# A change to a kernel

A Trainium2 kernel in raw Bass. Each change is traced through the code before it is run; then its result is given, and at the end why.

## The inputs

From the reference program:

~~~python
D_MODEL = 1024
BATCH = 1
SEQ = 1024
DEPTH = 1
BRANCH_WIDTH = D_MODEL // 2
N_BRANCHES = 4
CHUNK = 64
CONV_WIDTH = 4
NORM_EPS = 1e-6
HGRN_HEADS = 4
HGRN_EXPAND = BRANCH_WIDTH // HGRN_HEADS
HGRN_FDIM = HGRN_HEADS * HGRN_EXPAND
HGRN_VDIM = BRANCH_WIDTH
HGRN_VHEAD = HGRN_VDIM // HGRN_HEADS
SSD_DINNER = BRANCH_WIDTH
SSD_HEADDIM = 64
SSD_HEADS = SSD_DINNER // SSD_HEADDIM
SSD_GROUPS = 2
SSD_HPG = SSD_HEADS // SSD_GROUPS
SSD_STATE = 64
SSD_CONV_DIM = SSD_DINNER + 2 * SSD_GROUPS * SSD_STATE
GLA_HEADS = 4
GLA_KDIM = BRANCH_WIDTH // 2
GLA_VDIM = BRANCH_WIDTH
GLA_HEAD_K = GLA_KDIM // GLA_HEADS
GLA_HEAD_V = GLA_VDIM // GLA_HEADS
GLA_GATE_RANK = 16
GLA_GATE_NORMALIZER = 16.0
LRU_WIDTH = BRANCH_WIDTH
LRU_BLOCKS = 8
LRU_BLOCK = LRU_WIDTH // LRU_BLOCKS
LRU_C = 8.0
D_FF = ((8 * D_MODEL // 3 + 255) // 256) * 256
D_IN = sum(IN_SPLITS)
F32 = jnp.float32
_first_inputs = first_inputs
_narrow_inputs = first_inputs
DEPTH_2 = 2
D_HEAD = 64
GRID_W = 64
def setup_inputs(seed=0):
    out = dict(first_inputs(seed))
    for name, value in second_inputs(seed + 1).items():
        if name != "x":
            out[name + "_2"] = value
    return out
def setup_inputs(seed=0):
    import zlib
    import numpy as np
    out = dict(_drawn_inputs(seed))
    spreads = {}
    factors = {'gla_gate_b': 3.336,
     'lru_ba': 8.0,
     'lru_bx': 5.877,
     'norm_e_2': 3.571,
     'gq_a_2': 8.0,
     'gk_a_2': 8.0,
     'rpb_a_2': 4.7,
     'gq_b_2': 8.0,
     'gk_b_2': 8.0,
     'g_cq_2': 8.0,
     'g_ckv_2': 7.996,
     'gq_c_2': 8.0,
     'gk_c_2': 8.0,
     'gq_d_2': 21.64,
     'lam_q1_2': 16.159,
     'lam_k1_2': 34.712,
     'lam_k2_2': 42.564,
     'gk_d_2': 8.0,
     'g_sub_d_2': 8.0}
    for name, (base, spread) in spreads.items():
        noise = np.random.default_rng([zlib.crc32(name.encode()), seed]).standard_normal(out[name].shape)
        drawn = base * np.exp(spread * noise) if base else spread * noise
        out[name] = __import__('jax').numpy.asarray(drawn.astype(out[name].dtype))
    for name, factor in factors.items():
        out[name] = (out[name] * factor).astype(out[name].dtype)
    return out
~~~

## The kernel

This version passes the check below. Parts that the changes do not touch are left out, as marked.

~~~python
from contextlib import ExitStack
import itertools
import math
import numpy as np
import concourse.bass as bass
from concourse import mybir
F32 = mybir.dt.float32
F32R = mybir.dt.float32r
I32 = mybir.dt.int32
ALU = mybir.AluOpType
ACT = mybir.ActivationFunctionType
AX = mybir.AxisListType
# ... lines 13 to 32 left out
for _name, _n in [("nmix", 8), ("nffn", 8), ("nf", 8), ("ne", 8), ("no", 8), ("hnw", 1), ("gnw", 1),
                  ("scw", 24), ("scb", 6), ("lcw", 16), ("lcb", 4), ("ba", 4), ("bx", 4), ("lam", 4),
                  ("gb", 2), ("sd", 4), ("snw", 4), ("dtb", 1), ("alog", 1), ("gqa", 1), ("gka", 1),
# ... lines 36 to 39 left out
NPAR = _at
# ... lines 41 to 46 left out
CW = {n: CE + 8 + i * 70 for i, n in enumerate(["w64", "w96", "w128", "w256", "w1024", "weps"])}
NCST = CE + 8 + len(CW) * 70
def build(nc, a):
    with ExitStack() as ctx:
# ... lines 51 to 141 left out
        s_bias_in = sem("bias_in")
# ... lines 143 to 155 left out
        def A(i):
            return AR[:, i, :]
        def R(i):
            return ARR[i // 4][:, i % 4, :]
        def par(name, j=0, p=P):
            c = PC[name] + j
            return PAR[0:p, c:c + 1]
# ... lines 163 to 188 left out
        KREADY = []
# ... lines 190 to 201 left out
        def weave(main, side):
            main, side = iter(main), iter(side)
            for _ in main:
                next(side, None)
            for _ in side:
                pass
        def pause(steps):
            for _ in range(steps):
                yield
        def chain(steps, *preps):
            for prep in preps:
                n = 0
                for _ in prep:
                    n += 1
                    yield
                assert n <= steps
                for _ in range(steps - n):
                    yield
# ... lines 220 to 225 left out
        def _(pe):
# ... lines 227 to 232 left out
            def weight(src, n, m=P, kp=P, nk=8, dup=False):
                w = nw[0]
                nw[0] += 1
                loads.append((src, n, m, kp, nk, dup))
# ... lines 237 to 247 left out
            def two_after_norm(jobs, norm):
                t = norm_turn(norm)
                places = []
                for name, src in jobs:
# ... lines 252 to 254 left out
                    splits.append(("weight", w, P, 8))
                    nsplit[0] += 1
                    places.append((pt, n, w % 4))
                pe.wait_ge(s_wsplit, nsplit[0])
                splits.append(("norm", norm))
# ... lines 260 to 284 left out
            def split_gemm(name, src, nk, hi, lo, ready=None):
# ... lines 286 to 288 left out
                splits.append(("weight", w, P, nk))
# ... lines 290 to 305 left out
            def xgemm(name, src, m=P, dup=False):
# ... lines 307 to 309 left out
                splits.append(("weight", w, m, 8))
# ... lines 311 to 313 left out
            def xhalves(name, src):
# ... lines 315 to 317 left out
                splits.append(("weight", w, P, 8))
# ... lines 319 to 412 left out
            for g in range(2):
                pt, n = opn(("CB", g))
                pe.wait_ge(freed[n % 4], n // 4)
                banks.append((pt, n))
# ... lines 417 to 485 left out
            for u in range(6):
# ... lines 487 to 501 left out
                for l in range(-1, NLEV):
# ... lines 503 to 508 left out
                    for hh in range(nh if l < 0 else 1):
                        pt, n = opn(("P", u, l, hh))
                        pe.wait_ge(freed[n % 4], n // 4)
                        banks.append((pt, n))
# ... lines 513 to 633 left out
            def run(iters, jobs, first=None, ready={}):
# ... lines 635 to 639 left out
                for k, (ws, _) in enumerate(jobs):
                    for src, nk in ws:
                        body.append((src, n0 + k, nk))
                loads.append(("run", iters, nj, body))
# ... lines 644 to 683 left out
            for b in range(4):
# ... lines 685 to 689 left out
                for i in range(KD):
                    loads.append(("gate", 8 * b + i))
# ... lines 692 to 723 left out
            cnt = {"hn": 0, "hq": 0, "rope": 0, "unit": 0, "prob": 0}
# ... lines 725 to 730 left out
                    mm = pe.matmul(pt[0:m, h * 512:h * 512 + 512], mat, x[0:m, h * 512:h * 512 + 512],
                                   start=True, stop=True)
                mm.then_inc(filled[n % 4], 1)
            def hn(name, kind, srcs, m=P):
                pe.wait_ge(freed[bank(name)], turn(name))
                sums(("hn", cnt["hn"]), kind, srcs, m)
                cnt["hn"] += 1
            def hb(heads=1):
                spread(("hb", cnt["hn"] - 1), A(23), heads)
                return ("hb", cnt["hn"] - 1)
            def hq(name, kind, m=P):
                pe.wait_ge(freed[bank(name)], turn(name))
                pt, n = opn(("hq", cnt["hq"]))
                cnt["hq"] += 1
                pe.wait_ge(freed[n % 4], n // 4)
                for t in range(NT):
                    mm = pe.matmul(pt[:, 2 * t:2 * t + 2], A(22)[0:m, t * P:t * P + P],
                                   CST[0:m, CW[kind] + 6:CW[kind] + 8], start=True, stop=True)
                mm.then_inc(filled[n % 4], 1)
            def prep_a0():
                two_after_norm([(("qa", 0), cols(wie, EQA)), (("ka", 0), cols(wie, EKA))], 3)
                spread(("norm_fb",), A(19))
                xgemm(("va", 0), cols(wie, EVA))
                hn(("qa", 0), "w64", [A(22)])
                xgemm(("ga", 0), cols(wie, EG))
                hb(2)
                hn(("ka", 0), "w64", [A(28)])
                pe.wait_ge(freed[bank(("va", 0))], turn(("va", 0)))
                transposes(("vat", 0), A(27))
                KREADY.append(hb(2))
                yield
            def prep_a(p):
                yield
                half = xhalves(("qa", p), cols(wie, EQA + p * P))
                next(half)
                yield
                next(half)
                yield
                yield
                yield
                hn(("qa", p), "w64", [A(22)])
                half = xhalves(("ka", p), cols(wie, EKA + p * P))
                next(half)
                yield
                next(half)
                yield
# ... lines 777 to 793 stand in the diff
                next(half)
                yield
                yield
            def prep_b0():
                yield
                half = xhalves(("kb",), cols(wie, EKB))
                next(half)
                yield
                next(half)
                yield
                yield
                yield
                hn(("kb",), "w64", [A(22)])
                half = xhalves(("vb",), cols(wie, EVB))
                next(half)
                yield
                next(half)
                yield
                key = hb(2)
                yield
                pe.wait_ge(freed[bank(("vb",))], turn(("vb",)))
                transposes(("vbt",), A(27))
                yield
                rope(key, cm("pB"), A(6))
                yield
                yield
                yield
                yield
                half = xhalves(("qb", 0), cols(wie, EQB))
                next(half)
                yield
                next(half)
                yield
                yield
                yield
                rope(("qb", 0), cm("pB"), A(8))
                hq(("qb", 0), "w64")
                half = xhalves(("gb", 0), cols(wie, EG + 512))
                next(half)
                yield
                next(half)
                yield
            def prep_b(p):
                xgemm(("qb", p), cols(wie, EQB + p * P))
                yield
                rope(("qb", p), cm("pB"), A(8 + p % 2))
                hq(("qb", p), "w64")
                xgemm(("gb", p), cols(wie, EG + 512 + p * P))
                yield
            def prep_c0():
# ... lines 844 to 846 left out
                hn(("cq", 1), "w256", [A(22), A(24)])
                xgemm(("kpe",), cols(wio, OKPE, 32), m=32)
                hb()
                hn(("ckv",), "w128", [A(16)])
                last = hb()
                pe.wait_ge(freed[bank(last)], turn(last))
                yield
            def prep_c(h):
# ... lines 855 to 866 left out
                hn(("kc", h), "w96", [A(22)], 96)
                yield
                CREADY.append(hb())
# ... lines 870 to 873 left out
            def prep_d(h):
                xgemm(("qd", h), cols(wio, OQD + h * P))
                yield
                hq(("qd", h), "w64")
                xgemm(("kd", h), cols(wio, OKD + h * P))
                yield
                hn(("kd", h), "w64", [A(22)])
                yield
                DREADY.append(hb(2))
# ... lines 883 to 940 left out
            def att_a():
                def ready(p):
                    pe.wait_ge(freed[bank(KREADY[p])], turn(KREADY[p]))
                    pe.wait_ge(s_vs_in, 32 * (p + 1))
                return attend_windows(ready)
# ... lines 946 to 1071 left out
            weave(prep_a0(), ())
            weave(att_a(), itertools.chain(chain(16, prep_a(1), prep_a(2), prep_a(3)), prep_b0()))
            weave(att_b(), itertools.chain(chain(8, prep_b(1), prep_b(2), prep_b(3)), pause(2),
                                           heads_out("wout_e_half", woe, 0, 0)))
            weave(heads_out("wout_e", woe, 0, 4), ())
# ... lines 1077 to 1083 left out
            weave(prep_c0(), ())
            weave(prep_c(0), ())
            weave(prep_c(1), ())
            weave(att_c(), itertools.chain(chain(4, *[prep_c(h) for h in range(2, 8)]), chain(8, prep_d(0))))
            half = heads_out("wout_o_half", woo, KD, 0)
            weave(att_d(), itertools.chain(chain(8, *[prep_d(h) for h in range(1, 4)]), pause(4), itertools.islice(half, 5),
                                           pause(1), itertools.islice(half, 1), pause(3), half))
            weave(heads_out("wout_o", woo, KD, 4), ())
# ... lines 1092 to 1102 left out
        def _(sp):
            sp.dma_start(CST[:, :], a["cst"]).then_inc(s_cst_in, 16)
            sp.dma_start(PAR[:, :], a["par"]).then_inc(s_cst_in, 16)
# ... lines 1106 to 1126 left out
            for e in loads:
# ... lines 1128 to 1162 left out
                else:
# ... lines 1164 to 1168 left out
                    users.append(n)
                    w += 1
        @block.scalar
        def _(act):
# ... lines 1173 to 1192 left out
            def square(i, k):
                if k >= 3:
                    act.wait_ge(s_sumsq, norm_turn(i) * (KD - 1) + k - 2)
                act.activation(A(26 + k % 2) if k else A(28), H[:, k, :], ACT.Square,
                               scale=par("nf", k) if i == 3 else 1.0).then_inc(s_nsq, 1)
# ... lines 1198 to 1231 left out
            act.activation(SM[0:8, 0:1], par("alog", 0, 8), ACT.Exp).then_inc(s_nega, 1)
# ... lines 1233 to 1254 left out
            act.activation(A(0)[0:8, :], PS[bank(("dt",))][0:8, :], ACT.Identity, bias=par("dtb", 0, 8))\
# ... lines 1256 to 1376 left out
            for u in range(6):
# ... lines 1378 to 1383 left out
                if u >= 4:
                    act.wait_ge(filled[bank(("gz", u))], turn(("gz", u)))
                    act.activation(A(18), PS[bank(("gz", u))][:, :], ACT.Identity, bias=par("gb", u - 4))\
# ... lines 1387 to 1447 left out
            for k in range(4):
# ... lines 1449 to 1454 left out
                act.activation(A(18), PS[bank(("lr", k))][:, :], other(ACT.Sigmoid), bias=par("ba", k))\
# ... lines 1456 to 1458 left out
                act.activation(A(19), PS[bank(("li", k))][:, :], other(ACT.Sigmoid), bias=par("bx", k))\
# ... lines 1460 to 1514 left out
            cnt = {"hn": 0, "hq": 0, "unit": 0, "s": 0, "vs": 0}
# ... lines 1516 to 1530 left out
            def root(name=None):
                act.wait_ge(s_newton, done[s_seed.name])
                if name is None:
                    name = ("hn", cnt["hn"])
                    cnt["hn"] += 1
                seeds(name, A(23))
# ... lines 1537 to 1543 left out
                act.wait_ge(filled[bank(name)], turn(name))
                act.activation(y, PS[bank(name)][:, 0:16], ACT.Ln, bias=epsc).then_inc(s_act_step, 1)
                act.wait_ge(s_act_step, tick(s_act_step))
                act.activation(y, y, ACT.Exp, scale=-0.5).then_inc(s_qseed, 1)
                act.wait_ge(s_qseed, tick(s_qseed))
            def to_sbuf(name):
                act.wait_ge(filled[bank(name)], turn(name))
                act.activation(A(27), PS[bank(name)][:, :], ACT.Copy).then_inc(freed[bank(name)], 1)
                act.wait_ge(freed[bank(name)], turn(name))
            def to_tokens(name, dst):
                act.wait_ge(filled[bank(name)], turn(name))
                act.activation(dst, PS[bank(name)][:, :], ACT.Copy).then_inc(freed[bank(name)], 1)
                act.wait_ge(freed[bank(name)], turn(name))
            def bias(p):
                act.dma_start(A(25 + p % 2)[:, 0:960], a["rpb"][p]).then_inc(s_bias_in, 16)
                for m in range(0, P, 64):
                    act.dma_start(A(4 + p % 2)[m:m + 64, 0:960], a["rpb"][p][64 - m:P - m]).then_inc(s_bias_in, 16)
            def shifted(p):
                to_tokens(("vat", p), A(12 + p % 2))
                v, vs = tt(A(12 + p % 2)), tt(A(18 + p % 2))
                act.dma_start(vs[0:64, 0:7, :], v[64:128, 0:7, :]).then_inc(s_vs_in, 16)
                act.dma_start(vs[64:128, 0:7, :], v[0:64, 1:8, :]).then_inc(s_vs_in, 16)
            def prep_a0():
                bias(0)
                raw(("qa", 0), A(8), A(22))
                raw(("ka", 0), A(10), A(28))
                to_sbuf(("va", 0))
                root()
                gate(("ga", 0), A(14))
                root()
                shifted(0)
                yield
            def prep_a(p):
                if p >= 2:
                    act.wait_ge(s_negmax, 8 * (p - 1))
                bias(p)
                yield
                yield
                raw(("qa", p), A(8 + p % 2), A(22))
                yield
                yield
                yield
                root()
                yield
                raw(("ka", p), A(10 + p % 2), A(22))
# ... lines 1589 to 1598 stand in the diff
                yield
                if p >= 2:
                    last = ("O", 8 * (p - 1) - 1)
                    act.wait_ge(freed[bank(last)], turn(last))
                gate(("ga", p), A(14 + p % 2))
                yield
                yield
            def tables(which):
                act.dma_start(A(25), a["rope"][2 * which]).then_inc(s_tab_in, 16)
                act.dma_start(A(26), a["rope"][2 * which + 1]).then_inc(s_tab_in, 16)
            def gate(name, dst):
                act.wait_ge(filled[bank(name)], turn(name))
                act.activation(dst, PS[bank(name)][:, :], other(ACT.Silu)).then_inc(freed[bank(name)], 1)
                act.wait_ge(freed[bank(name)], turn(name))
                logs()
            def prep_b0():
                act.wait_ge(s_negmax, 24)
                act.dma_start(A(25), a["rope"][0]).then_inc(s_tab_in, 16)
                act.dma_start(A(28), a["rope"][1]).then_inc(s_tab_in, 16)
                yield
                yield
                raw(("kb",), A(6), A(22))
                yield
                yield
                yield
                root()
                yield
                to_sbuf(("vb",))
                yield
                yield
                to_tokens(("vbt",), A(12))
                yield
                yield
                yield
                act.wait_ge(s_rope_tmp, 1)
                key_twice(10, 0)
                yield
                yield
                yield
                raw(("qb", 0), A(8), A(22), gain=par("gqb"))
                yield
                yield
                yield
                qroot()
                yield
                act.wait_ge(freed[bank(("O", 23))], turn(("O", 23)))
                gate(("gb", 0), A(14))
                yield
# ... lines 1647 to 1650 left out
            def prep_b(p):
                raw(("qb", p), A(8 + p % 2), A(22), gain=par("gqb"))
# ... lines 1653 to 1658 left out
            def prep_c0():
# ... lines 1660 to 1669 left out
                root()
# ... lines 1671 to 1681 left out
                root()
# ... lines 1683 to 1686 left out
            def prep_c(h):
# ... lines 1688 to 1691 left out
                raw(("qc", h), A(CQ[h % 4]), A(22), 96, par("gqc", 0, 96), (A(27), (64,), 16, s_rot_in[0]))
# ... lines 1693 to 1702 left out
                act.activation(kt[0:64, :], t[0:64, :], ACT.Copy, scale=par("gkc", 0, 64)).then_inc(s_act_step, 1)
# ... lines 1704 to 1712 left out
                root()
# ... lines 1714 to 1718 left out
            def prep_d(h):
# ... lines 1720 to 1723 left out
                raw(("qd", h), A(8 + h % 2), A(22), gain=par("gqd"), turned=(A(27), (0, 64), 8, s_rot_in[0]))
                yield
                qroot()
                raw(("kd", h), A(10 + h % 2), A(22), gain=par("gkd"), turned=(A(28), (0, 64), 8, s_rot_in[1]))
                yield
                root()
# ... lines 1730 to 1746 left out
            def att_a():
                for s in range(32 + LAG + 1):
                    if LAG <= s < 32 + LAG:
                        copy_turned(s - LAG)
                    yield
                    if s < 32:
                        cnt["s"] += 1
                        act.wait_ge(s_negmax, cnt["s"])
                        for rr in range(2):
                            c = 2 * (s % 2) + rr
                            x = A(16 + s % 2)[:, rr * 512:rr * 512 + 512]
                            done_one = s_pexp if rr else s_act_step
                            act.activation(x, x, ACT.Exp, bias=SM[:, 20 + c:21 + c], accum_out=SM[:, 24 + c:25 + c])\
                                .then_inc(done_one, 1)
                            act.wait_ge(done_one, tick(done_one))
                    yield
                cnt["unit"] += 32
# ... lines 1764 to 1814 left out
            def att_d():
                base = cnt["unit"]
                for s, _ in enumerate(attend(32)):
                    yield
                    if s >= 8 and s % 8 == POST:
# ... lines 1820 to 1824 left out
                        root(("odn", h))
            weave(prep_a0(), ())
            weave(att_a(), itertools.chain(chain(16, prep_a(1), prep_a(2), prep_a(3)), prep_b0()))
# ... lines 1828 to 1841 left out
            weave(att_b(), itertools.chain(chain(8, prep_b(1), prep_b(2)), prep_b(3), high_e()))
# ... lines 1843 to 1850 left out
            weave(prep_c0(), ())
            weave(prep_c(0), ())
            weave(prep_c(1), ())
            weave(att_c(), itertools.chain(chain(4, *[prep_c(h) for h in range(2, 8)]), chain(8, prep_d(0))))
# ... lines 1855 to 1865 left out
            weave(att_d(), itertools.chain(chain(8, *[prep_d(h) for h in range(1, 4)]), high_o()))
# ... lines 1867 to 1876 left out
        def _(v):
# ... lines 1878 to 1914 left out
            def norm(i, w):
# ... lines 1916 to 1918 left out
                for k in range(KD):
                    STT(A(8 + k), H[:, k, :], par(w, k), rb[:, :], ALU.mult, ALU.mult).then_inc(s_normed, 1)
# ... lines 1921 to 1939 left out
            def conv(src, dst, w, nf, fi, b):
                TS(dst, src, par(w, 3 * nf + fi), par(b, fi), ALU.mult, ALU.add).then_inc(s_dve_step, 1)
                v.wait_ge(s_dve_step, tick(s_dve_step))
                for s in (1, 2, 3):
                    STT(dst[:, s:L], src[:, 0:L - s], par(w, (3 - s) * nf + fi), dst[:, s:L], ALU.mult, ALU.add).then_inc((s_conv if s == 3 else s_dve_step), 1)
# ... lines 1945 to 2066 left out
            def ssd_scale(g):
                rb = spread(("ynb", g))
                for j in (2 * g, 2 * g + 1):
                    STT(A(4 + j), A(8 + j), par("snw", j), rb[:, :], ALU.mult, ALU.mult).then_inc(s_ys, 1)
                    v.wait_ge(s_ys, tick(s_ys))
                free(("ynb", g))
            for k in range(-1, 4):
# ... lines 2074 to 2084 left out
                STT(A(8 + k), A(8 + k), par("sd", k), PS[bank(("y", k))][:, :], ALU.mult, ALU.add)\
# ... lines 2086 to 2095 left out
            for u in range(6):
# ... lines 2097 to 2185 left out
                for hh in range(nh):
                    newton(("on", u, hh), A(22))
                    ob = ("onb", u, hh)
                    STT(A(24), A(24), par("hnw" if u < 4 else "gnw"), spread(ob)[:, :], ALU.mult, ALU.mult)\
# ... lines 2190 to 2279 left out
            cnt = {"hn": 0, "hq": 0, "unit": 0, "rope": 0}
# ... lines 2281 to 2283 left out
            v.wait_ge(s_lam_e, tick(s_lam_e))
            def hn():
                newton(("hn", cnt["hn"]), A(23))
                cnt["hn"] += 1
            def hb(x, g, m=P):
                name = ("hb", cnt["hn"] - 1)
                STT(x[0:m, :], x[0:m, :], g[0:m], spread(name)[0:m, :], ALU.mult, ALU.mult).then_inc(freed[bank(name)], 1)
                v.wait_ge(freed[bank(name)], turn(name))
            def hq(rs, scale):
                name = ("hq", cnt["hq"])
                cnt["hq"] += 1
                v.wait_ge(s_qseed, cnt["hq"])
                y, z = A(23)[:, 512:528], A(23)[:, 528:544]
                STT(z, PS[bank(name)][:, 0:16], EPS, y, ALU.add, ALU.mult).then_inc(freed[bank(name)], 1)
                v.wait_ge(freed[bank(name)], turn(name))
                STT(z, z, -0.5, y, ALU.mult, ALU.mult).then_inc(s_dve_step, 1)
                v.wait_ge(s_dve_step, tick(s_dve_step))
                STT(z, z, 1.5, y, ALU.add, ALU.mult).then_inc(s_qnewton, 1)
                v.wait_ge(s_qnewton, tick(s_qnewton))
                TS(rs, z, scale).then_inc(s_dve_step, 1)
                v.wait_ge(s_dve_step, tick(s_dve_step))
            def rope(x, m=P):
                i = cnt["rope"]
                cnt["rope"] += 1
                v.wait_ge(filled[bank(("rope", i))], turn(("rope", i)))
                t = PS[bank(("rope", i))]
                TT(A(27)[0:m, :], t[0:m, :], A(28)[0:m, :], ALU.mult)\
                    .then_inc(freed[bank(("rope", i))], 1)
                v.wait_ge(freed[bank(("rope", i))], turn(("rope", i)))
                TT(x[0:m, :], x[0:m, :], A(25)[0:m, :], ALU.mult).then_inc(s_dve_step, 1)
                v.wait_ge(s_dve_step, tick(s_dve_step))
                TT(x[0:m, :], x[0:m, :], A(27)[0:m, :], ALU.add).then_inc(s_rope_tmp, 1)
                v.wait_ge(s_rope_tmp, tick(s_rope_tmp))
            def bias(p):
                v.wait_ge(s_bias_in, 48 * (p + 1))
                for i in (25, 4):
                    b = A(i + p % 2)[:, 0:960].rearrange("p (r c) -> p r c", c=64)
                    m = CST[:, CNB:CNB + 64].rearrange("p (o c) -> p o c", o=1).to_broadcast([P, 15, 64])
                    TT(b, b, m, ALU.add).then_inc(s_dve_step, 1)
                    v.wait_ge(s_dve_step, tick(s_dve_step))
            def prep_a0():
                bias(0)
                hn()
                hb(A(8), par("gqa"))
                hn()
# ... lines 2329 to 2345 stand in the diff
            def rotate(x, tmp, ndma, rows=slice(0, P), i=0):
                turns[i] += 16 * ndma
                v.wait_ge(s_rot_in[i], turns[i])
                TT(tmp[rows, :], tmp[rows, :], A(26)[rows, :], ALU.mult).then_inc(s_dve_step, 1)
                v.wait_ge(s_dve_step, tick(s_dve_step))
                TT(x[rows, :], x[rows, :], A(25)[rows, :], ALU.mult).then_inc(s_dve_step, 1)
                v.wait_ge(s_dve_step, tick(s_dve_step))
                TT(x[rows, :], x[rows, :], tmp[rows, :], ALU.add).then_inc(s_rope_tmp, 1)
                v.wait_ge(s_rope_tmp, tick(s_rope_tmp))
            def kb(x, m=P):
                name = ("hb", cnt["hn"] - 1)
# ... lines 2357 to 2374 stand in the diff
            def prep_b(p):
                yield
                rope(A(8 + p % 2))
                hq(RS[p % 2], 0.125)
                yield
            def prep_c0():
                hn()
                name = ("hb", cnt["hn"] - 1)
                STT(A(18), A(18), par("gcq", 0), spread(name)[:, :], ALU.mult, ALU.mult).then_inc(s_dve_step, 1)
                v.wait_ge(s_dve_step, tick(s_dve_step))
                hb(A(19), par("gcq", 1))
                hn()
                hb(A(28), par("gckv"))
                v.wait_ge(s_tab_in, 64)
                rotate(A(21), A(27), 2, slice(64, 96))
                yield
            def prep_c(h):
                yield
                hq(RS[h % 4], 96 ** -0.5)
                rotate(A(CQ[h % 4]), A(27), 2, slice(64, 96))
                yield
                hn()
                yield
                kb(A(CK[h % 4]), 96)
                yield
            def prep_d(h):
                yield
                if h == 0:
                    v.wait_ge(s_tab_in, 96)
                hq(RS[h % 2], 0.125)
                rotate(A(8 + h % 2), A(27), 4)
                yield
                rotate(A(10 + h % 2), A(28), 4, i=1)
                hn()
                yield
                kb(A(10 + h % 2))
                yield
                yield
            def attend(kind, nu, scale, odst, gate, nv, o0):
                base = cnt["unit"]
                nm = 2 if kind == "D" else 1
                for s in range(nu + LAG + 1 + (4 if kind == "D" else 0)):
                    if s < nu:
                        b = base + s
                        mx = SM[:, 34:36]
                        c0 = 2 * (b % 2)
                        for m in range(nm):
                            v.wait_ge(filled[bank(("S", b, m))], turn(("S", b, m)))
                            t = PS[bank(("S", b, m))]
                            if kind == "A":
                                if b >= 2:
                                    v.wait_ge(filled[bank(("T", b - 2))], turn(("T", b - 2)))
                                p = (b // 8)
                                for rr in range(2):
                                    r = 2 * (b % 8) + rr
                                    off = min(max(r - 4, 0), 8) - r + 7
                                    step = STT(A(16 + b % 2)[:, rr * 512:rr * 512 + 512], t[:, rr * 512:rr * 512 + 512],
                                           0.125, A((4 if rr else 25) + p % 2)[:, off * 64:off * 64 + 512], ALU.mult, ALU.add)
                                    if rr:
                                        step.then_inc(freed[bank(("S", b, 0))], 1)
                                        v.wait_ge(freed[bank(("S", b, 0))], turn(("S", b, 0)))
                                    else:
                                        step.then_inc(s_dve_step, 1)
                                        v.wait_ge(s_dve_step, tick(s_dve_step))
                                v.tensor_reduce(mx, A(16 + b % 2).rearrange("p (r c) -> p r c", r=2), AX.X, ALU.max).then_inc(s_dve_step, 1)
                                v.wait_ge(s_dve_step, tick(s_dve_step))
                                TS(SM[:, 20 + c0:22 + c0], mx, -1.0).then_inc(s_negmax, 1)
                                v.wait_ge(s_negmax, tick(s_negmax))
                            else:
                                v.tensor_reduce(mx[:, 0:1], t[:, :], AX.X, ALU.max).then_inc(s_dve_step, 1)
                                v.wait_ge(s_dve_step, tick(s_dve_step))
                                STT(SM[:, 20 + c0 + m:21 + c0 + m], mx[:, 0:1], -1.0, row_scale(kind, s, m), ALU.mult, ALU.mult)\
                                    .then_inc(s_negmax, 1)
                                v.wait_ge(s_negmax, tick(s_negmax))
                    if LAG + 1 <= s < nu + LAG + 1:
                        u = s - LAG - 1
                        b = base + u
                        v.wait_ge(filled[bank(("O", b))], turn(("O", b)))
                        t = PS[bank(("O", b))]
                        oo, od = o0(u), odst(u)
                        q = slice((u % 8) * P, (u % 8) * P + P)
                        if kind == "D":
                            v.tensor_copy(od[:, q], t[:, 0:P])\
                                .then_inc(freed[bank(("O", b))], 1)
                            v.wait_ge(freed[bank(("O", b))], turn(("O", b)))
                        else:
                            gname, g = gate(u)
# ... lines 2462 to 2467 stand in the diff
                            v.wait_ge(s_pexp, b + 1)
                        for m in range(nm):
                            if kind != "A":
                                v.wait_ge(freed[bank(("S", b, m))], turn(("S", b, m)))
                        if s >= 2:
                            v.wait_ge(filled[bank(("T", b - 2))], turn(("T", b - 2)))
                        n2 = 2 if kind in "AD" else 1
                        rc = SM[:, 38:40]
                        pr = A(16 + (b % 2) * nm)
                        v.reciprocal(rc[:, 0:n2], SM[:, 24 + c0:24 + c0 + n2]).then_inc(s_dve_step, 1)
                        v.wait_ge(s_dve_step, tick(s_dve_step))
                        if kind == "A":
                            TS(pr[:, 0:512], pr[:, 0:512], rc[:, 0:1]).then_inc(s_dve_step, 1)
                            v.wait_ge(s_dve_step, tick(s_dve_step))
                            TS(pr[:, 512:L], pr[:, 512:L], rc[:, 1:2]).then_inc(s_probs, 1)
                            v.wait_ge(s_probs, tick(s_probs))
                        elif kind == "D":
                            TT(rc[:, 1:2], rc[:, 1:2], SM[:, 29:30], ALU.mult).then_inc(s_dve_step, 1)
                            v.wait_ge(s_dve_step, tick(s_dve_step))
                            TS(pr, pr, rc[:, 0:1]).then_inc(s_dve_step, 1)
                            v.wait_ge(s_dve_step, tick(s_dve_step))
                            STT(pr, A(17 + (b % 2) * nm), rc[:, 1:2], pr, ALU.mult, ALU.add).then_inc(s_probs, 1)
                            v.wait_ge(s_probs, tick(s_probs))
                        else:
                            TS(pr, pr, rc[:, 0:1]).then_inc(s_probs, 1)
                            v.wait_ge(s_probs, tick(s_probs))
                    yield
                cnt["unit"] += nu
            def att_a():
                return attend("A", 32, 1.0, lambda u: A(u // 8), lambda u: (("ga", u // 8), A(14 + u // 8 % 2)), P,
                              lambda u: 0)
            def attend_pairs(kind, scale, out, gname):
                base = cnt["unit"]
                nu = 32
                for s in range(nu + 2):
                    if s < nu:
                        b = base + s
                        for m in range(2):
                            i = (2 * s + m) % 4
                            v.wait_ge(filled[bank(("S", b, m))], turn(("S", b, m)))
                            v.tensor_reduce(SM[:, 34 + m:35 + m], PS[bank(("S", b, m))][:, :], AX.X, ALU.max)\
                                .then_inc(s_dve_step, 1)
                            v.wait_ge(s_dve_step, tick(s_dve_step))
                            STT(SM[:, 20 + i:21 + i], SM[:, 34 + m:35 + m], -1.0, row_scale(kind, s, m), ALU.mult, ALU.mult)\
                                .then_inc(s_negmax, 1)
                            v.wait_ge(s_negmax, tick(s_negmax))
                    if s >= 2:
                        b, p, u = base + s - 2, (s - 2) // 8, (s - 2) % 8
                        v.wait_ge(filled[bank(("O", b))], turn(("O", b)))
                        g = (gname, p)
                        v.wait_ge(freed[bank(g)], turn(g))
                        q = slice(u * P, u * P + P)
                        TT(out(p)[:, q], PS[bank(("O", b))][:, 0:P], A(14 + p % 2)[:, q], ALU.mult)\
                            .then_inc(freed[bank(("O", b))], 1)
                        v.wait_ge(freed[bank(("O", b))], turn(("O", b)))
                    if s < nu:
                        b = base + s
                        for m in range(2):
                            i = (2 * s + m) % 4
                            v.wait_ge(freed[bank(("S", b, m))], turn(("S", b, m)))
                            v.reciprocal(SM[:, 38 + m:39 + m], SM[:, 24 + i:25 + i]).then_inc(s_dve_step, 1)
                            v.wait_ge(s_dve_step, tick(s_dve_step))
                            TS(PROB[kind][i], PROB[kind][i], SM[:, 38 + m:39 + m]).then_inc(s_probs, 1)
                            v.wait_ge(s_probs, tick(s_probs))
                    yield
                cnt["unit"] += nu
            def att_b():
                return attend_pairs("B", 0.125, lambda p: A(4 + p), "gb")
            def att_c():
                return attend_pairs("C", 96 ** -0.5, lambda p: A(p), "gc")
            def att_d():
                steps = attend("D", 32, 0.125, lambda u: A(4 + u // 8), None, P, lambda u: 0)
                for s, _ in enumerate(steps):
                    yield
                    if s >= 8 and s % 8 == POST:
                        newton(("odn", s // 8 - 1), A(23))
                    if s >= 8 and s % 8 == POST + 1:
                        h = s // 8 - 1
                        ob = ("odb", h)
                        STT(A(4 + h), A(4 + h), SM[:, 28:29], spread(ob)[:, :], ALU.mult, ALU.mult)\
                            .then_inc(freed[bank(ob)], 1)
                        v.wait_ge(freed[bank(ob)], turn(ob))
                        v.wait_ge(freed[bank(("gd", h))], turn(("gd", h)))
# ... lines 2551 to 2557 stand in the diff
                TT(R(k), A(k), XH[:, k, :], ALU.subtract).then_inc(s_elo, 1)
                v.wait_ge(s_elo, tick(s_elo))
            def lows(ks):
                for k in ks:
                    low(k)
                    yield
            def half_in(name, at):
                for k in range(KD):
                    n = (name, k)
                    v.wait_ge(h_in[k], at)
                    if name == "wout_e_half":
                        STT(H[:, k, :], H[:, k, :], par("nf", k), A(24), ALU.mult, ALU.mult).then_inc(s_dve_step, 1)
                        v.wait_ge(s_dve_step, tick(s_dve_step))
                    v.wait_ge(filled[bank(n)], turn(n))
                    TT(H[:, k, :], H[:, k, :], PS[bank(n)][:, :], ALU.add).then_inc(freed[bank(n)], 1)
                    v.wait_ge(freed[bank(n)], turn(n))
                    yield
            half = half_in("wout_e_half", 48)
            weave(att_b(), itertools.chain(chain(8, prep_b(1), prep_b(2)), prep_b(3), lows(range(6)), pause(1), lows([6]),
                                           itertools.islice(half, 7)))
            low(7)
            weave(half, ())
            residual_norm("wout_e", 4)
            norm(4, "no")
            v.wait_ge(freed[bank(("lam",))], turn(("lam",)))
            TT(SM[:, 29:30], SM[:, 33:34], SM[:, 32:33], ALU.subtract).then_inc(s_dve_step, 1)
            v.wait_ge(s_dve_step, tick(s_dve_step))
            TS(SM[:, 29:30], SM[:, 29:30], -LAM_INIT, None, ALU.add).then_inc(s_dve_step, 1)
            v.wait_ge(s_dve_step, tick(s_dve_step))
            TS(SM[:, 28:29], par("gsub"), 1.0 - LAM_INIT).then_inc(s_dve_step, 1)
            v.wait_ge(s_dve_step, tick(s_dve_step))
            weave(prep_c0(), ())
            weave(prep_c(0), ())
            weave(prep_c(1), ())
            weave(att_c(), itertools.chain(chain(4, *[prep_c(h) for h in range(2, 8)]), chain(8, prep_d(0))))
            def together(one, other):
                for _ in zip(one, other):
                    yield
            half = half_in("wout_o_half", 64)
            weave(att_d(), itertools.chain(chain(8, *[prep_d(h) for h in range(1, 4)]), lows(range(4)),
                                           together(lows((4, 5)), half), itertools.islice(half, 1),
                                           together(lows([6]), half), itertools.islice(half, 1),
                                           pause(1), itertools.islice(half, 1), pause(3), itertools.islice(half, 1)))
            low(7)
            weave(half, ())
# ... lines 2603 to 2634 left out
def constants():
# ... lines 2636 to 2642 left out
    cst[:64, CW["w64"] + 6] = 1 / 64.0
    cst[64:, CW["w64"] + 7] = 1 / 64.0
# ... lines 2645 to 2686 left out
def pack(x):
    par = np.zeros((P, NPAR), np.float32)
    def put(name, v):
# ... lines 2690 to 2693 left out
        par[:v.shape[1], c:c + v.shape[0]] = v.T
# ... lines 2695 to 2714 left out
    for k, n in (("gqa", "gq_a_2"), ("gka", "gk_a_2"), ("gqb", "gq_b_2"), ("gkb", "gk_b_2"),
# ... lines 2716 to 2724 left out
    return par
def kernel(**inputs):
    import numpy as _np
    import concourse.bacc as _bacc
    from concourse.bass_utils import run_bass_kernel_spmd as _run
# ... lines 2730 to 2743 left out
    give("par", pack(inputs))
# ... lines 2745 to 2753 left out
~~~

## The check

Each version is built for the chip and then run in the instruction-level simulator with its race detector on. The run must end, and the outputs must be finite and agree with the reference within bounds. A version can fail by a data race, a semaphore race, a deadlock, NaN or inf, wrong values, a read of memory that it has not written, or a refusal by the build. The simulator fills memory that was never written with NaN and refuses most reads of bytes that still belong to an earlier tile.

## Change 1, to the kernel above

~~~diff
--- before.py
+++ after.py
@@ -777,17 +777,17 @@
                 hb(2)
                 yield
                 yield
+                hn(("ka", p), "w64", [A(22)])
                 half = xhalves(("va", p), cols(wie, EVA + p * P))
                 next(half)
                 yield
                 next(half)
                 yield
-                hn(("ka", p), "w64", [A(22)])
+                KREADY.append(hb(2))
                 yield
                 pe.wait_ge(freed[bank(("va", p))], turn(("va", p)))
                 transposes(("vat", p), A(27))
                 yield
-                KREADY.append(hb(2))
                 half = xhalves(("ga", p), cols(wie, EG + p * P))
                 next(half)
                 yield
@@ -1589,10 +1589,10 @@
                 yield
                 yield
                 yield
+                root()
                 yield
                 to_sbuf(("va", p))
                 yield
-                root()
                 yield
                 shifted(p)
                 yield
@@ -2329,19 +2329,17 @@
                 hb(A(10), par("gka"))
                 yield
             def prep_a(p):
-                yield
-                yield
+                yield from pause(5)
                 hn()
                 yield
                 hb(A(8 + p % 2), par("gqa"))
-                yield
+                yield from pause(3)
+                hn()
+                yield
+                hb(A(10 + p % 2), par("gka"))
+                yield from pause(2)
                 bias(p)
-                yield
-                hn()
-                yield
-                hb(A(10 + p % 2), par("gka"))
-                yield
-                yield
+                yield from pause(4)
             turns = [0, 0]
             def rotate(x, tmp, ndma, rows=slice(0, P), i=0):
                 turns[i] += 16 * ndma
@@ -2357,18 +2355,14 @@
                 TT(x[0:m, :], x[0:m, :], spread(name)[0:m, :], ALU.mult).then_inc(freed[bank(name)], 1)
                 v.wait_ge(freed[bank(name)], turn(name))
             def prep_b0():
-                yield
-                yield
+                yield from pause(5)
                 hn()
                 yield
                 hb(A(6), par("gkb"))
-                yield
+                yield from pause(2)
                 v.wait_ge(s_tab_in, 32)
                 rope(A(6))
-                yield
-                yield
-                yield
-                yield
+                yield from pause(9)
                 rope(A(8))
                 hq(RS[0], 0.125)
                 yield
@@ -2462,6 +2456,8 @@
                             v.wait_ge(freed[bank(gname)], turn(gname))
                             TT(od[:, q], t[:, 0:P], g[:, q], ALU.mult).then_inc(freed[bank(("O", b))], 1)
                             v.wait_ge(freed[bank(("O", b))], turn(("O", b)))
+                    if kind == "A":
+                        yield
                     if s < nu:
                         b = base + s
                         if kind == "A":
@@ -2551,7 +2547,7 @@
                         TT(A(4 + h), A(4 + h), A(14 + h % 2), ALU.mult).then_inc(s_od_done, 1)
                         v.wait_ge(s_od_done, tick(s_od_done))
             weave(prep_a0(), ())
-            weave(att_a(), itertools.chain(chain(8, prep_a(1), prep_a(2), prep_a(3)), prep_b0()))
+            weave(att_a(), itertools.chain(chain(16, prep_a(1), prep_a(2), prep_a(3)), prep_b0()))
             def low(k):
                 v.wait_ge(s_ehi, tick_of["ehi"] + 1)
                 tick_of["ehi"] += 1
~~~

### Trace

1. Hunks in order.
 - PE `prep_a(p)`: `hn(("ka", p), ...)` moves ahead of the two `va` half projections. `KREADY.append(hb(2))` moves ahead of the `transposes(("vat", p), A(27))`. This touches the order of PSUM bank turns (`opn`), A(22), A(23) and `freed`/`filled`.
 - ACT `prep_a(p)`: `root()` moves from after `to_sbuf(("va", p))` to before it. It touches A(23), `s_newton` and the seeds.
 - DVE `prep_a(p)`: from 8 side steps to 16, with `hn`, `hb` and `bias` at new steps and `bias(p)` after the second `hb`.
 - DVE `prep_b0`: pauses lengthened.
 - DVE `attend`: for kind "A", a second `yield` between the O product and the probability normalisation.
 - DVE weave: `chain(8, ...)` becomes `chain(16, ...)`.

2. Step counts on DVE `prep_a`: pause 5, then `hn`, yield (6), `hb` q, pause 3 (9), `hn`, yield (10), `hb` k, pause 2 (12), `bias`, pause 4 (16). The assertion `n <= steps` holds at 16. The generator's trailing code after yield 16 is empty. On PE the moved lines add and remove no yield, and likewise on ACT. Counts stay within 16 there as in the starting code.

3. Number of main trips. DVE `attend("A", 32, ...)` runs s from 0 to 32+LAG, which is 33+LAG trips with two yields each: 66+2·LAG. ACT `att_a` runs `range(32 + LAG + 1)` with two yields each, the same count. Side items: 48 for the three `prep_a`, then `prep_b0`. DVE `prep_b0`: 5+1+2+9+1 = 18 yields, total 66. ACT `prep_b0` yields: 2, 3 after raw, 1 after root, 2 after `to_sbuf`, 3 after `to_tokens`, 3 after `key_twice`, 3 after raw, 1 after `qroot`, 1 after gate, with at least 19 in sight. All three engines now run the side at the same rate of two per unit.

4. In `weave`, main runs to its yield first, then one side step. So side segment j follows main segment j. DVE main segment 2s (up to its first yield) holds S reading, negmax and the O product; segment 2s+1 holds the reciprocal and TS. ACT segment 2s holds `copy_turned(s-LAG)`; segment 2s+1 holds the Exp for s.

5. Are the side segments aligned over engines for p=1? Segments counted from 0 within `prep_a`.
 PE: seg 0 empty; seg 1 qa half 0; seg 2 qa half 1; 3 and 4 empty; seg 5: `hn(qa)`, ka half 0; seg 6 ka half 1; then the lines shown as left out (at most a yield) and `hb(2)`.
 By the printed text after `next(half)` and `yield` come lines 777 onward: `hb(2)`, yield, yield, then new `hn(ka)`. So seg 7 is `hb(2)`, seg 8 empty, seg 9: `hn(ka)` and va half 0; seg 10: va half 1; seg 11: `hb(2)` for ka; seg 12: wait va freed and vat transposes; seg 13: ga half 0; seg 14: ga half 1; 15 and the tail.
 ACT: seg 0 bias DMA; seg 2 `raw(qa)`; seg 5 `root()`; seg 6 `raw(ka)`; the hunk begins at line 1589 with three yields: segs 7, 8 empty, seg 9 `root()`; seg 10 `to_sbuf(va)`; seg 11 empty; seg 12 `shifted(p)`; seg 13; seg 14 gate.
 DVE: seg 5 `hn`; seg 6 `hb` q; seg 9 `hn`; seg 10 `hb` k; seg 12 `bias`.

6. Does `raw(ka)` on ACT at seg 6 write A(22) after PE's sums over qa's squares? PE `hn(qa)` is seg 5. ACT `root()` at seg 5 waits for the filled hn bank, so the sums have finished before `raw(ka)`. That closes for A(22).

7. A(23) holds the seeds and Newton result, read by PE `spread` in `hb`. The second `root()` writes A(23) on ACT at seg 9, after PE's `hb` for q at seg 7 has read it. What orders them? `root` first waits `filled[bank(name)]` presumably inside `seeds`, for hn(ka), issued on PE at seg 9, after the `hb` matmuls of seg 7. Matmuls complete in program order per the Trainium skill's TensorE page, so hn(ka)'s fill implies the spread has read A(23). Good.
 `key` naming: PE `hb` uses `cnt["hn"] - 1`: at seg 7 that is qa's, at seg 11 ka's. DVE `hb` uses the same: between its `hn` at 5 and 9 the count is qa's. Matched.

8. The bank order. Each bank turn n uses bank n % 4 and waits `freed[n % 4] >= n // 4`. Order on PE in `prep_a` becomes qa, hn, ka, hb, hn, va, hb, vat, ga, where before it was qa, hn, ka, hb, va, hn, vat, hb, ga. Whether `opn` for these draws from the S/T/O sequence too is in left-out lines; `bank` and `turn` derive from that same order. Each one has to be freed by a consumer before the PE can open four later.

9. Deadlock test at seg 9: PE `hn(ka)` first waits `freed[bank(ka)]`, from ACT `raw(ka)` at seg 6: fine. It opens hn, then `va` half 0. DVE's `hn` (Newton) at seg 9 waits ACT `root` at seg 9, fed by PE seg 9. PE's seg 9 waits come from earlier segments. ACT `root()` waits `s_newton` for the previous Newton, DVE seg 5. PE seg 10 va half 1; ACT seg 10 waits it; DVE `hb` k at seg 10 waits PE seg 11's spread, so DVE runs one segment behind PE. With `hb` q: DVE seg 6 waits for PE seg 7.

10. Does PE reach seg 7 and 11 without DVE progressing beyond seg 6 or 10? Side seg 6 of p=1 is global step 6, and PE main step 7 precedes PE side 7. PE's main order per unit is left out (lines 883 to 940). If PE's main step 7 needed DVE's main step 7, a cycle would form. DVE main step 7 is the odd half of unit s=3: the reciprocal and TS that make `s_probs`. DVE side 6 precedes it in DVE's queue. PE main step 7 may contain transposes `("T", ...)`, which wait on `s_probs`. The transposes trail by LAG units: ACT `copy_turned(s-LAG)` is in main step 2s. For T(3-LAG) with LAG at least 1, the probabilities needed are of unit 2 or lower, in DVE main step 5, before side 6. For T the DVE wait `filled[T(b-2)]` at `b` implies LAG of at most 2, since T(s-LAG) must come by unit s.

11. PE main step 7 could also contain S(4), whose bank must be freed. S banks are freed by DVE's second STT at main step 2s; S(3) is DVE step 6, before side 6. Good, provided S(4)'s bank predecessor is S(3) or older. O(b) is consumed at s = b+LAG+1, DVE main step 2(b+LAG+1). If PE step 7 opens O(3-LAG), an older O(2-LAG) is freed at DVE step 6. All precede DVE side 6. Same parity for seg 10 versus 11: even DVE side step 10 waits for PE main step 11. DVE even steps are complete there, and the odd step 11 supplies only `s_probs` of unit 5, needed by T(5) at later units.

12. For the same question before the change: DVE did both halves in one segment. The new interior yield makes the DVE side work of even j run ahead of the reciprocal of that unit. Could ACT be blocked behind PE behind DVE? ACT side 6, `raw(ka)`, waits PE side 6. ACT main step 7 Exp(3) waits negmax from DVE step 6: fine.

13. Data across the new yield in `attend`. Locals: `b` is recomputed as `base + s`. `c0` is set in the first `if s < nu` and unchanged by the O part. `t` is not used afterwards. `n`, `mx` SM[:, 34:36] is consumed before the yield. `rc` is SM[:, 38:40], written after. Does side DVE work use SM 20-27 or A(16)/A(17)? `newton` and `hb` use A(23) and operands; `bias` writes A(25+p%2), A(4+p%2). None overlap. For kind "D", no yield is added, so att_d's `s % 8 == POST` indexing is unchanged.

14. Bias: DVE `bias(p)` adds the mask to A(25+p%2) and A(4+p%2) at seg 12, global step 16(p-1)+12. First use is at b = 8p, main step 16p; 12 < 16 holds. The DMA refill for p=2: ACT waits `s_negmax >= 8`, so pair 0's units have read A(25), A(4). p=3: waits 16. ACT side seg 0 of p=2 is global step 16, after ACT main step 16. DVE `s_negmax` 8 is step 14. Fine. The mask work of p=1 uses A(26), A(5): who else reads them? Not changed. In `prep_b0` ACT's tables wait 24 negmax: A(25) was read by pair 2 (25+0), finished at 24; A(28) is not rpb.

15. The A(8+p%2), A(10+p%2) readiness for S. PE's `ready(p)` waits `freed` of `KREADY[p]`, hb of ka, freed by DVE at seg 10. The q factor at seg 6 precedes in DVE order, with its own wait. KREADY append now at seg 11, global 11 for p=1; `ready(1)` runs when S(8) is issued, near step 16 or one unit earlier at 14. Index exists earlier than before. For DVE writing A(8+p%2) with p=2 at step 22: A(8) was last read by S(7). ACT `raw(("qa",2))` writes it already at step 18, with S(7) consumed, since ACT waited `s_negmax >= 8`. Closed.

16. ACT order around A(27) and A(23). `to_sbuf(va)` writes A(27) at seg 10; reader is PE transposes at seg 12. Is an earlier A(27) reader pending? The prior is vat(p-1), whose fill ACT waited on in `shifted`. `shifted(p)` writes A(12+p%2) and A(18+p%2): same place as before relative to units. For p=2 it writes A(12), A(18), read by pair 0's O matmuls, at step 28, with O(7) long finished; ACT's `copy_turned` and the later gates are serial. A visible wait at this place is absent, yet hn(ka,2)'s fill by PE at step 25 follows O(7) on the in-order PE, and ACT's seg 12 waits vat's fill. Closed by that fill. A(27) is also used by DVE `rope` in `prep_b0`: written by DVE after PE read it for vbt.

17. `prep_b0` on DVE. Segs: 5 `hn`, 6 `hb` kb, 8 wait tab and `rope(A(6))`, 17 `rope(A(8))` and `hq`. PE: seg 1, 2 kb; seg 5 `hn(kb)`, vb half 0; seg 6 vb half 1; seg 7 `hb`; seg 8 wait vb freed and vbt; seg 9 `rope(key)`. Seg 14, 15 qb halves; counting: after seg 9 four yields give 13, where qb half 0 sits; 14 half 1; 17 rope(qb) and `hq`, with gb half 0; 18 gb half 1. ACT: seg 2 raw kb, 5 root, 6 `to_sbuf(vb)`, 8 `to_tokens(vbt)`, 11 `key_twice` after `s_rope_tmp >= 1`, 14 raw qb, 17 `qroot`, 18 wait freed O(23), gate.
 DVE seg 8 rope waits PE seg 9 (even behind odd: global 56 against 57, same parity as steps 10 and 11). DVE `rope` writes A(27): did PE finish vbt's read? vbt at PE seg 8 precedes rope's matmul at seg 9, whose fill DVE waits. A(28): ACT DMAs the table into it; `s_tab_in >= 32` waits. Closed.

18. The ACT gate at seg 18 waits O(23) freed: DVE step 2(24+LAG), near 50; global 48+18=66. Fine. In `prep_a`, ACT gate(ga,p) for p=2 at global 16+14=30 waits O(7) freed, DVE step 2(8+LAG) ≤ 20. DVE's wait for `freed[bank(ga)]` for p=1 is at unit 8+LAG+1, past step 16, gate at 14. Closed.

19. `RS[0]` and `hq`: DVE seg 17 waits `s_qseed` from ACT seg 17, from PE `hq` seg 17. The use of A(23) columns 512:528 is unchanged. With few main trips left (66+2·LAG against 66 and more), the drain loop in `weave` finishes any rest; order per engine stays the listed one.

20. Remaining: bank reuse. hn(ka) now opens before va. PE seg 9 opens hn then va; seg 11 opens hb; if three later turns follow before hb is freed, the next opener waits on DVE step 10, whose only requirement is that hb. ACT frees va at seg 10, needing only va half 1. At step 9, hb(qa) opened at 7 is freed by DVE side 6. None of these consumers waits on an opener later than its own bank, except through main segments, tested in 10 and 11. ACT's `root()` needing Newton of DVE seg 5 also closes: before the change the DVE consumers ran late against PE by the chain(8) schedule; now they match.

21. Weighing: no fault found. The riskiest accesses are the second `root()` overwriting A(23), closed by the fill of hn(ka), and DVE `hb` at an even step waiting PE's next odd step, closed by the T lag as far as printed. PE's `att_a` body is left out, so a cycle through a bank there is the residual risk. The forecast is that the kernel runs to the end with unchanged values.

Verdict before the run: it passes the check (chance of passing: 80 in 100).

### Result

The version passed the check. It also gave the right result on a Trainium2 chip.

## Why change 1 passed

A near version failed with a semaphore race:

~~~text
SemaphoreRace: Activation (I-20703) increments semaphore 179:bias_in from 96 to 112 and is not ordered after DVE (I-25465)'s wait for it >= 96, which can be met by Activation (I-20599) (incremented it to 64), Activation (I-20600) (incremented it to 80), Activation (I-20601) (incremented it to 96) and also by Activation (I-20600) (incremented it to 80), Activation (I-20601) (incremented it to 96) and this update: on hardware the wait may pass after either.
~~~

From that version to this one:

~~~diff
--- before.py
+++ after.py
@@ -2338,8 +2338,7 @@
                 yield
                 hb(A(10 + p % 2), par("gka"))
+                yield from pause(2)
+                bias(p)
                 yield from pause(4)
-                bias(p)
-                yield
-                yield
             turns = [0, 0]
             def rotate(x, tmp, ndma, rows=slice(0, P), i=0):
~~~

The weakest place is the wait in DVE `bias(p)`: `v.wait_ge(s_bias_in, 48 * (p + 1))`. ACT adds the next 48 as soon as `act.wait_ge(s_negmax, 8 * (p - 1))` passes. In the printed code nothing but ACT's waits on `s_negmax` orders these increments after the earlier ones, so for pairs 1 and 2 the wait for pair p must stand on DVE before the increment that brings `s_negmax` to 8p.

With two yields per unit, unit 7's `s_negmax` increment, the eighth, is in DVE main step 14. In the passing version two `pause(2)` steps follow `hb` at step 10, so `yield from pause(2)` puts `bias(1)` at step 12. The wait for 96 then precedes negmax 8, which precedes ACT's `bias(2)`. For p=2 the wait for 144 is at step 28, before negmax 16 at step 30.

The near version has `yield from pause(4)` ahead of `bias(p)`, so it runs in side step 14, after main step 14. Negmax 8 is already given, and ACT's first DMA of `bias(2)` may raise `bias_in` from 96 to 112 before the wait passes. The message names exactly that increment, DVE's wait for 96 and the three earlier updates to 64, 80 and 96. Its rule is that a wait which different sets of increments can meet is refused. `bias(0)` is protected because ACT's second `root()` waits for a Newton step that DVE issues after it.

The trace in hindsight. The forecast was right, but the deciding order was never tested. Step 14 had all its numbers ("12 < 16 holds", "`s_negmax` 8 is step 14") and compared the mask work only with its first use. The comparison that matters is 12 < 14, wait before release.

Step 5 is false in "the lines shown as left out (at most a yield)": those lines are printed in the kernel, and `hb(2)` comes directly after the yield. Its segment numbers hold. Step 7 is false in "`root` first waits `filled[bank(name)]`": the printed `root()` first waits for `s_newton`. Step 20 is false in "the DVE consumers ran late against PE": under `chain(8, ...)` DVE's `hn` and `hb` stood in side steps 2, 3, 5 and 6, one step per unit, and PE's in segments 5, 7, 11 and 13, two per unit, so they stood in the same units. Now DVE's `hb` steps 6 and 10 stand one step before PE's 7 and 11.

Step 7's "presumably inside `seeds`" and the bounds on LAG and the T, S and O turns in steps 10, 11 and 16 rested on left-out lines. The pass settles the doubt about a cycle through PE's `att_a`. Step 21 leaves `bias_in` out of the riskiest places.

To carry over. When side work is moved inside a woven schedule, check each cumulative semaphore wait against the signal that releases the producer's next increments. Unless the next increments are otherwise ordered after the ones the wait counts, the wait must come earlier in its engine's order than that signal, even where the data's first use is later.
